# A change to a kernel

A Trainium2 kernel in raw Bass. Each change is traced through the code before it is run; then its result is given, and at the end why.

## The inputs

From the reference program:

~~~python
D_MODEL = 1024
BATCH = 1
SEQ = 512
DEPTH = 1
DEC_BATCH = 1
DEC_SEQ = 2048
PAST_LEN = 128
MIX_WIDTH = D_MODEL
FOURIER_WIDTH = D_MODEL // 2
N_FOURIER_GROUPS = 4
FOURIER_GROUP = FOURIER_WIDTH // N_FOURIER_GROUPS
HEAD_DIM = 64
N_HEADS = (MIX_WIDTH - FOURIER_WIDTH) // HEAD_DIM
N_KV_HEADS = 2
Q_PER_KV = N_HEADS // N_KV_HEADS
ATTN_WIDTH = N_HEADS * HEAD_DIM
KV_WIDTH = N_KV_HEADS * HEAD_DIM
IN_WIDTH = FOURIER_WIDTH + ATTN_WIDTH + 2 * KV_WIDTH
WINDOW = 128
BLOCK = 128
D_FF = 4 * D_MODEL
LN_EPS = 1e-5
DEEPNORM_ALPHA = (2.0 * DEPTH) ** 0.25
DEEPNORM_BETA = (8.0 * DEPTH) ** -0.25
NEG_BIG = -1e30
kernel_name = 'hymba_fnet_swa_alibi_deepnorm_encoder'
_drawn_inputs = setup_inputs
def setup_inputs(seed: int = 0) -> dict:
    key = jax.random.key(seed)
    ks = jax.random.split(key, 16)
    f32 = jnp.float32
    nrm = lambda k, shape, s: jax.random.normal(k, shape, f32) * s
    return {
        'x_prompt': nrm(ks[0], (BATCH, SEQ, D_MODEL), 1.0),
        'x_sample': nrm(ks[1], (DEC_BATCH, DEC_SEQ, D_MODEL), 1.0),
        'ln_emb_g': 1.0 + nrm(ks[2], (D_MODEL,), 0.02),
        'ln_emb_b': nrm(ks[3], (D_MODEL,), 0.02),
        'w_in': nrm(ks[4], (DEPTH, D_MODEL, IN_WIDTH), D_MODEL ** -0.5),
        'w_fourier': nrm(ks[5], (DEPTH, N_FOURIER_GROUPS, FOURIER_GROUP, FOURIER_GROUP), FOURIER_GROUP ** -0.5),
        'sink_logits': nrm(ks[6], (DEPTH, N_HEADS), 0.5),
        'w_out': nrm(ks[7], (DEPTH, MIX_WIDTH, D_MODEL), DEEPNORM_BETA * MIX_WIDTH ** -0.5),
        'ln_mix_g': 1.0 + nrm(ks[8], (DEPTH, D_MODEL), 0.02),
        'ln_mix_b': nrm(ks[9], (DEPTH, D_MODEL), 0.02),
        'w_ff1': nrm(ks[10], (DEPTH, D_MODEL, D_FF), D_MODEL ** -0.5),
        'w_ff2': nrm(ks[11], (DEPTH, D_FF, D_MODEL), DEEPNORM_BETA * D_FF ** -0.5),
        'ln_ffn_g': 1.0 + nrm(ks[12], (DEPTH, D_MODEL), 0.02),
        'ln_ffn_b': nrm(ks[13], (DEPTH, D_MODEL), 0.02),
    }
def setup_inputs(seed=0):
    import zlib
    import numpy as np
    out = dict(_drawn_inputs(seed))
    spreads = {}
    factors = {'ln_emb_b': 2.796,
     'sink_logits': 8.0,
     'ln_mix_g': 7.653,
     'ln_mix_b': 7.287,
     'ln_ffn_g': 8.284,
     'ln_ffn_b': 7.924}
    for name, (base, spread) in spreads.items():
        noise = np.random.default_rng([zlib.crc32(name.encode()), seed]).standard_normal(out[name].shape)
        drawn = base * np.exp(spread * noise) if base else spread * noise
        out[name] = __import__('jax').numpy.asarray(drawn.astype(out[name].dtype))
    for name, factor in factors.items():
        out[name] = (out[name] * factor).astype(out[name].dtype)
    return out
~~~

## The kernel

This version passes the check below. Parts that the changes do not touch are left out, as marked.

~~~python
import itertools
import math
from contextlib import ExitStack
import numpy as np
import concourse.bass as bass
from concourse import mybir
F32 = mybir.dt.float32
F32R = mybir.dt.float32r
ACT = mybir.ActivationFunctionType
ALU = mybir.AluOpType
P = 128
D = 1024
KT = D // P
SEQS = ((0, 512), (512, 2048))
TOK = sum(s for _, s in SEQS)
GRP = 512
NG = TOK // GRP
TPG = GRP // P
NT = TOK // P
FOUR = 512
NFG = 4
FOURIER_HALF = P // 2
HD = 64
NH = 8
# ... lines 25 to 29 left out
FROW = VROW + NKV * HD
UNITS = IN_W // P
# ... lines 32 to 34 left out
QSCALE = -1.0 / math.sqrt(HD)
# ... lines 36 to 49 left out
def split_mm(tensor, out, w_hi, w_lo, m_hi, m_lo, first, last, again=False):
# ... lines 51 to 56 left out
class Phase:
    def __init__(self, nc, ctx, phase, held):
        self.nc, self.ctx, self.phase, self.held, self.used = nc, ctx, phase, held, []
# ... lines 60 to 64 left out
    def sb(self, name, shape, dt=F32):
        return self.ctx.enter_context(self.nc.sbuf_tensor(f"{self.phase}_{name}", shape, dt))
    def ps(self, name, shape):
        return self.ctx.enter_context(self.nc.psum_tensor(f"{self.phase}_{name}", shape, F32))
    def sem(self, name):
        self.used.append(self.nc.alloc_semaphore(f"{self.phase}_{name}"))
        return self.used[-1]
# ... lines 72 to 78 stand in the diff
        al = Phase(nc, ctx, "a", held)
        x_nrm = place[:, 0:TPG * D].rearrange("p (j c) -> p j c", j=TPG)
        xg_own, gain, shift = (place[:, (TPG + i) * D:(TPG + i + 1) * D] for i in range(3))
        w_raw = place[:, (TPG + 3) * D:]
# ... lines 83 to 89 left out
        stage = al.sb("stage", [P, 4, GRP])
# ... lines 91 to 96 left out
        bank = al.ps("bank", [P, 8, 512])
# ... lines 98 to 105 left out
        x_ld, x_free = al.sems("x_ld", TPG), al.sem("x_free")
        stats_done, var_done, rstd_done = al.sem("stats_done"), al.sem("var_done"), al.sem("rstd_done")
        xn_ready = al.sem("xn_ready")
# ... lines 109 to 121 stand in the diff
            return len(range(s, UNITS, 4))
        block = al.block()
        @block.sync
        def _(sp):
# ... lines 126 to 146 left out
            def store_sums(g, j):
                sp.wait_ge(quad_done, 4 * g + j + 1)
                sp.sem_inc(passed, 1)
                sp.dma_start(t_d[bass.ds((4 * g + j) * P, P), :].rearrange("p (b c) -> p b c", b=4),
                             quad[:, j % 2, :, :]).then_inc(t_st[j % 2], 16)
# ... lines 152 to 155 left out
            def store_up(p):
                sp.wait_ge(quad_done, 4 * (NG - 1) + p + 1)
# ... lines 158 to 164 stand in the diff
                if more:
# ... lines 166 to 208 stand in the diff
                for j in range(TPG):
                    pool.wait_ge(x_free, (g - 1) * TPG + j + 1)
                    pool.dma_start(x_in[:, j, :], x[bass.ds(g * GRP + j * P, P), :]).then_inc(x_ld[j], 16)
# ... lines 212 to 231 left out
        def _(dve):
# ... lines 233 to 334 left out
            for i, (raw, hi, lo) in enumerate(first_tables):
# ... lines 336 to 338 left out
                dve.wait_ge(t_raw_ld[i], 16)
                dve.tensor_copy(hi, raw)
                dve.drain()
# ... lines 342 to 348 stand in the diff
                act.sem_inc(stage_st[s], 16)
            for j in range(TPG):
                act.sem_inc(xn_st[j], 16)
# ... lines 352 to 363 left out
            def body(g, first):
                early = 3 if first else KT
                if first:
                    for k in range(early):
                        w_high_rest(k)
                for k in range(KT):
                    act.wait_ge(turned, g * KT + KT + k + 1)
                    act.copy(xt_hi[:, k, :], bank[:, k, :]).then_inc(xt_hi_done, 1)
                if first:
                    for k in range(KT):
# ... lines 374 to 384 stand in the diff
                body(g, False)
        @block.tensor
        def _(pe):
            pe.sem_inc(turned, KT)
            pe.wait_ge(ident_in, 16)
            def body(g, first):
# ... lines 391 to 398 left out
                else:
                    pe.wait_ge(xn_ready, g * TPG + TPG)
                    for k in range(KT):
                        pe.wait_ge(stage_done, g * UNITS + (k + 9 if k < UNITS - 8 else k + 1))
                        for j in range(TPG):
# ... lines 404 to 419 stand in the diff
                                      xt_lo[:, k, :], k == 0, k == KT - 1)
                    mm.then_inc(proj_done, 1)
# ... lines 422 to 425 left out
    q, half = n // 4, n // 2
# ... lines 427 to 430 left out
    first, middle = (u[:, :, at] if len(u.shape) == 3 else u[:, at:at + 1] for at in (0, size // 2))
# ... lines 432 to 435 left out
def fold_short(dve, u_short, half_fold, ends, bias):
    size = SEQS[0][1]
    halves = half_fold.rearrange("p h (i s) -> p h i s", i=4)
    parts = ((slice(0, 2), ALU.subtract), (slice(2, 4), ALU.add))
    for tiles, op in parts:
        for h, (a, b, _) in enumerate(half_sums(u_short[:, tiles, :], size, op)):
            dve.tensor_tensor(halves[:, h, tiles, :], a, b, op)
    end_terms(dve, ends, bias, 0, u_short[:, 2:4, :], size)
    dve.drain()
    to = u_short.rearrange("p i t -> p (i t)")[:, 0:1024].rearrange("p (k i s) -> p k i s", k=2, i=4)
# ... lines 446 to 454 stand in the diff
    EVEN = COUNT * STEP
# ... lines 456 to 466 left out
    ENDS = {0: 0, 3: 2, 4: 3, 5: 4, 6: 5}
    with ExitStack() as ctx:
        al = Phase(nc, ctx, "b", held)
        chan, wf, in_ld = mixing
# ... lines 471 to 477 stand in the diff
        u_left = al.sb("u_left", [P, LONG + SHORT])
# ... lines 479 to 488 stand in the diff
        U_LD = {"sine0": 32, "sine1": 32, "left_short": 64, "left": 64, "cosine0": 16, "cosine1": 16}
        turned, z_hi_done, z_split = al.sem("turned"), al.sem("z_hi_done"), al.sem("z_split")
        mix_made, mix_done = al.sem("mix_made"), al.sem("mix_done")
# ... lines 492 to 500 stand in the diff
        def y_read(n, part):
            return ([(y_act, 2 * n + part + 1)] if n in BY_ACT else []) + (
# ... lines 503 to 506 left out
        def _(sp):
            tok0, size = SEQS[1]
            tok, tok_short = slice(tok0, tok0 + size), slice(SEQS[0][0], SEQS[0][0] + SHORT)
            def rows(at, count, cols):
                return proj_d[FROW + at:FROW + at + count, cols]
            def load_sines(i, u, loaded):
                for half in range(2):
                    sp.dma_start(u[half * HD:(half + 1) * HD, :], rows(FOUR // 2 + i * P + (1 - half) * HD, HD, tok)
                                 ).then_inc(loaded, 16)
            def load_left(cols, at, loaded):
                for g in range(NFG):
# ... lines 518 to 532 stand in the diff
            sp.wait_ge(short_act, NFG)
            sp.wait_ge(short_dve, NFG)
            sp.dma_start(heads_d[0:FOUR, tok_short].rearrange("(g c) t -> c g t", c=P),
                         out[0].rearrange("p (g t) -> p g t", t=SHORT)).then_inc(out_st[0], 16)
            for g in range(NFG):
# ... lines 538 to 549 stand in the diff
        @block.vector
        def _(dve):
            def fold(n):
                dve.wait_ge(u_ld[n], U_LD[units[n]])
                size = SHORT if is_short(n) else LONG
                q, u = size // 4, place[n][:, 0:size]
                cosine = not units[n].startswith("sine")
                dve.drain()
                for h, (a, b, op) in enumerate(half_sums(u, size, ALU.add if cosine else ALU.subtract)):
                    dve.tensor_tensor(half_fold[:, h, 0:q], a, b, op)
                if cosine:
                    end_terms(dve, ends, bias, ENDS[n], u, size)
                dve.drain()
                for kind in range(2):
                    dve.tensor_tensor(folds(n)[:, kind, :], half_fold[:, 0, 0:q], half_fold[:, 1, 0:q],
                                      ALU.add if cosine == (kind == 0) else ALU.subtract).then_inc(fold_done, 1)
            def table_low(i):
                hi, lo = tables[2 + i]
                dve.wait_ge(t_hi_done, i + 1)
                dve.tensor_tensor(lo, raw_tables[i], hi.bitcast(F32), ALU.subtract).then_inc(t_split, 1)
# ... lines 570 to 607 left out
            def mirrored_long(g):
# ... lines 609 to 615 stand in the diff
                                ).then_inc(long_dve, 1)
# ... lines 617 to 625 stand in the diff
            for n in range(2, N - 1):
                fold(n + 1)
# ... lines 628 to 635 left out
        def _(act):
# ... lines 637 to 639 left out
            def z_high(n):
                w = folds(n).shape[2]
                if n >= 2:
                    act.wait_ge(summed, 2 * (n - 1))
                for kind in range(2):
# ... lines 645 to 650 stand in the diff
# ... lines 651 to 693 left out
            def straight_long(g):
# ... lines 695 to 701 stand in the diff
                act.wait_ge(mixed_long, 2 * i + 2)
# ... lines 703 to 710 stand in the diff
            z_high(3)
# ... lines 712 to 722 left out
        def _(pe):
            def turn(n):
                if n:
# ... lines 726 to 733 stand in the diff
            def sums(n, part):
                if n > 1 or n and part:
                    for sem, count in y_read(n - 1, part):
# ... lines 737 to 801 left out
            for n in range(N):
# ... lines 803 to 808 left out
# ... lines 809 to 815 stand in the diff
    PT_BACK = (2, 2, 5, 3, 3, 3, 3, 3)
    with ExitStack() as ctx:
        al = Phase(nc, ctx, "c", held)
        k_raw, vt_raw, q_raw, snk, k_ld, v_ld, q_ld, snk_in = operands
        bias = al.sb("bias", [P, NH, 3 * P])
        ka = al.sb("ka", [P, NKV, TOK], F32R)
        kb = al.sb("kb", [P, NKV, TOK], F32R)
# ... lines 823 to 828 stand in the diff
        den = al.sb("den", [P, 2, NH])
        rden = al.sb("rden", [P, 2, NH])
# ... lines 831 to 837 stand in the diff
        pv = al.ps("pv", [P, 2, NH, HD])
# ... lines 839 to 844 left out
# ... lines 845 to 851 stand in the diff
        lasts = [(t + s) // P - 1 for t, s in SEQS]
# ... lines 853 to 880 left out
            def body(b, s, kbs, nxt):
                for h in range(NH):
                    before(b, s, h, nxt)
                    step(b, s, h, kbs, nxt)
# ... lines 885 to 889 left out
        passed, passed_pool, passed_dve = al.sem("passed"), al.sem("passed_pool"), al.sem("passed_dve")
        heads_v = heads_d[FOUR:, :].rearrange("(k p) t -> p k t", p=P)
        @block.sync
        def _(sp):
            sp.dma_start(bias[:], bias_d).then_inc(bias_in, 16)
            load_w_out(sp)
            def store(b, s, kbs, nxt):
                sp.wait_ge(ot_done, b + 1)
# ... lines 898 to 905 stand in the diff
                wait(pool, q_split, b - 1)
                load_queries(pool, b, s)
# ... lines 908 to 915 left out
            def body(b, s, kbs, nxt):
                if not isinstance(b, int) or b + 2 < NB:
                    load_q(b + 2, s)
# ... lines 919 to 924 stand in the diff
        def _(dve):
# ... lines 926 to 944 left out
            def denominators(b, s):
                dve.wait_ge(sink_exp, b + 1)
                dve.tensor_tensor(den[:, s, :], esum[:, s, :], esink[:, s, :], ALU.add)
                dve.drain()
                dve.reciprocal(rden[:, s, :], den[:, s, :])
# ... lines 950 to 955 stand in the diff
                                  ).then_inc(o_nrm_done, 1)
            def sink_minus_max(b, s):
                dve.drain()
# ... lines 959 to 1084 left out
    chan = np.zeros((P, NFG, 2, P))
    for g in range(NFG):
        c = np.array(fourier_channels(g))
        ends = c == 0
# ... lines 1089 to 1110 left out
def mix_rows(n):
# ... lines 1112 to 1119 stand in the diff
        yg = place2[:, 2 * D + 4 * P:4 * D + 4 * P].rearrange("p (s c) -> p s c", s=2)
        w_hi = al.sb("w_hi", [P, KT, D], F32R)
        w_lo = al.sb("w_lo", [P, KT, D], F32R)
        h_raw, xn, h_ld, xn_ld = first_tiles
        h_hi = al.sb("h_hi", [P, 2, KT, P], F32R)
# ... lines 1125 to 1131 stand in the diff
        mv = al.sb("mv", [P, 2, 2])
# ... lines 1133 to 1139 left out
        mix_done, y_done = al.sem("mix_done"), al.sem("y_done")
# ... lines 1141 to 1147 stand in the diff
        @block.sync
        def _(sp):
            sp.dma_start(gain, ln_g.partition_broadcast(P)).then_inc(const_in, 16)
            sp.dma_start(shift, ln_b.partition_broadcast(P)).then_inc(const_in, 16)
            for n in range(NT):
# ... lines 1153 to 1158 left out
                if n == 13:
                    load_w_first(sp)
            sp.wait_ge(mixed_done, NT // 2)
# ... lines 1162 to 1168 stand in the diff
                pool.wait_ge(h_split, n - 1)
                pool.dma_start(h_raw[:, n % 2, :, :], heads_v[:, :, mix_rows(n)]).then_inc(h_ld[n % 2], 16)
# ... lines 1171 to 1179 left out
                                   ).then_inc(rstd_done, 1)
# ... lines 1181 to 1186 stand in the diff
# ... lines 1187 to 1225 left out
        def _(dve):
# ... lines 1227 to 1230 left out
                                  ALU.subtract).then_inc(h_split, 1)
# ... lines 1232 to 1237 stand in the diff
                    add = dve.scalar_tensor_tensor(y[:, s, cols], xn[:, s, cols], ALPHA, mix[:, s, h, :],
# ... lines 1239 to 1282 left out
        def _(pe):
# ... lines 1284 to 1310 left out
            for n in range(2, NT):
                product(n)
# ... lines 1313 to 1319 stand in the diff
    BANK = {"P1": 0, "P2": 0, "P6": 1, "P7": 1, "P5": 2, "P3": 2, "P4": 3}
    with ExitStack() as ctx:
        al = Phase(nc, ctx, "u", held)
        x_hi = al.sb("x_hi", [P, NPROD, 4, 4, P], F32R)
        x_first, w_raw, x_first_ld, w_ld, (p1, u3, c22, h, h_sum) = first
        NFIRST = len(x_first_ld)
# ... lines 1326 to 1334 left out
        bank = al.ps("bank", [P, 2, 4, 512])
        x_ld = [*x_first_ld, *al.sems("x_ld", NPROD - NFIRST)]
# ... lines 1337 to 1347 left out
        passed = al.sem("passed")
        block = al.block()
        LAST = len(UP_GROUPS) - 1
# ... lines 1351 to 1381 left out
            def store_sums(g, n, p):
                size, col = UP_GROUPS[g][1], first_pair(g) * P
                sp.wait_ge(h_summed, n + 2)
                sp.sem_inc(passed, 1)
                sp.dma_start(h_d[3:7, bass.ds(p * P, P), col:col + size].rearrange("s p c -> p s c"),
                             h_sum[:, :, 0:size]).then_inc(h_sum_st, 16)
            def body(g, p, s, start, end):
                n = g * NP + p
                sp.wait_ge(wb_split, n + 1)
                sp.sem_inc(passed, 1)
                if (g or start) and not end:
                    load_w_sums(p + 1)
                elif end and g < LAST:
                    if g == 0:
                        sp.wait_ge(w_sum_st, 16 * (NP - 2))
                    load_w_sums(0)
                if not end:
                    if not (g == LAST and isinstance(p, int) and p == NP - 2):
                        load_w(n + 2, s, 0 if isinstance(p, int) and p == NP - 2 else p + 2)
                    else:
                        sp.wait_ge(h_st[11], 16 * (NP + 1))
                        load_down(sp, s)
                elif g < LAST:
                    load_w(n + 2, s, 1)
                else:
                    load_down(sp, s)
                if not start:
                    store_sums(g, n - 1, p - 1)
                elif g:
                    store_sums(g - 1, n - 1, NP - 1)
                for c in (11, 22, 21):
                    store_h(g, n, c, p)
                    if c == 11 and g == 0 and not start and not end:
                        store_w_sums(n + 1, p + 1)
            load_w_sums(0)
            pairs(sp, body)
        @block.gpsimd
# ... lines 1419 to 1424 stand in the diff
                    pool.dma_start(x_slot(x_lo, g, j), xb_d[q:first_pair(g + 1), :, j, :].rearrange("q p c -> p q c")
                                   ).then_inc(x_ld[j], 16)
# ... lines 1427 to 1523 left out
        def _(act):
# ... lines 1525 to 1591 left out
            for c in c_read:
                act.sem_inc(c_read[c], 1)
                if c != 12:
                    act.sem_inc(h_st[c], 16)
            act.sem_inc(h_summed, 1)
# ... lines 1597 to 1602 stand in the diff
            pairs(act, body)
# ... lines 1604 to 1661 left out
    LAST = len(UP_GROUPS) - 1
# ... lines 1663 to 1668 left out
        al = Phase(nc, ctx, "e", held)
# ... lines 1670 to 1685 left out
        bank = al.ps("bank", [P, 2, 4, 512])
        const_in, const_set = al.sem("const_in"), al.sem("const_set")
        h, h_sum, h_st, h_sum_st = last_pair
# ... lines 1689 to 1894 left out
def build(nc, d, s, y):
    held = []
    with ExitStack() as ctx:
        ident = ctx.enter_context(nc.sbuf_tensor("ac_ident", [P, P], F32))
        snk = ctx.enter_context(nc.sbuf_tensor("c_snk", [P, NH], F32))
        ctx.enter_context(nc.sbuf_tensor("pad", [P, 24], F32))
        vt_raw = ctx.enter_context(nc.sbuf_tensor("c_vt_raw", [P, TOK], F32))
        wf = vt_raw[:, 0:NFG * P].rearrange("p (g d) -> p g d", d=P)
        chan = vt_raw[:, NFG * P:3 * NFG * P].rearrange("p (g i r) -> p g i r", i=2, r=P)
        q_raw = ctx.enter_context(nc.sbuf_tensor("c_q_raw", [P, 2, NH, P], F32))
        k_raw = ctx.enter_context(nc.sbuf_tensor("c_k_raw", [P, NKV, TOK], F32))
        u_short = q_raw[:].rearrange("p s h t -> p (s h t)").rearrange("p (i t) -> p i t", t=SEQS[0][1])
        u_short_ld = nc.alloc_semaphore("b_u_short_ld")
        wide = [d[f"table{i}"].shape[1] for i in range(2)]
        keys_flat = k_raw[:].rearrange("p v t -> p (v t)")
        long_raw = [keys_flat[:, i * wide[1]:(i + 1) * wide[1]] for i in range(2)]
        table_raw = [keys_flat[:, 2 * wide[1]:2 * wide[1] + wide[0]], *long_raw, *long_raw]
        t_raw_ld = [nc.alloc_semaphore(f"b_t_raw_ld{i}") for i in range(5)]
        in_ld, snk_in, v_ld = (nc.alloc_semaphore(name) for name in ("b_in_ld", "c_snk_in", "c_v_ld"))
        k_ld = [nc.alloc_semaphore(f"c_k_ld{g}") for g in range(NG)]
# ... lines 1915 to 1918 left out
        def load_short_unit(sp):
            tok = slice(SEQS[0][0], SEQS[0][0] + SEQS[0][1])
            sines = s["proj"][FROW + FOUR // 2:FROW + FOUR, tok].rearrange("(i c) t -> c i t", c=P)
            for half in range(2):
                sp.dma_start(u_short[half * HD:(half + 1) * HD, 0:2, :], sines[(1 - half) * HD:(2 - half) * HD, :, :]
# ... lines 1924 to 1929 stand in the diff
        with ExitStack() as over:
            for i, width in enumerate((wide[0], wide[1], wide[1])):
                if i == 2:
                    at = 2 * (wide[0] + wide[1])
                    rest = over.enter_context(nc.sbuf_tensor("b_folding", [P, (TPG + 3) * D - at], F32))
                tile = over.enter_context(nc.sbuf_tensor(f"b_table{i}", [P, 2, width], F32R))
                split_tables.append((tile[:, 0, :], tile[:, 1, :]))
        half_fold = rest[:, 0:1024].rearrange("p (h s) -> p h s", h=2)
        ends, bias = (rest[:, 1024 + i * 12:1036 + i * 12].rearrange("p (e k) -> p e k", k=2) for i in range(2))
        parts = ctx.enter_context(ExitStack())
        place_ab = parts.enter_context(nc.sbuf_tensor("ab_place", [P, (TPG + 3) * D + 4 * IN_W], F32))
# ... lines 1941 to 1950 stand in the diff
                    tok = slice(g * GRP, (g + 1) * GRP)
# ... lines 1952 to 1956 left out
            def load_queries(pool, b, slot=None):
                slot = b if slot is None else slot
# ... lines 1959 to 1966 stand in the diff
            keys = k_raw[:].rearrange("p v t -> p (v t)")
            w_raw = [tile.rearrange("p (b c) -> p b c", b=4) for tile in (
# ... lines 1969 to 1972 left out
# ... lines 1973 to 1978 stand in the diff
                                 ).then_inc(w_ld[p], 16)
            def load_x_first(pool):
# ... lines 1981 to 1983 left out
            with ExitStack() as mixing:
# ... lines 1985 to 1994 left out
                def load_w_out(sp):
                    for k in range(KT):
# ... lines 1997 to 2005 stand in the diff
            raw_first = [tile.rearrange("p b c -> p (b c)")[:, half * D:(half + 1) * D] for tile in w_raw for half in range(2)]
# ... lines 2007 to 2013 stand in the diff
# ... lines 2014 to 2039 left out
~~~

## The check

Each version is built for the chip and then run in the instruction-level simulator with its race detector on. The run must end, and the outputs must be finite and agree with the reference within bounds. A version can fail by a data race, a semaphore race, a deadlock, NaN or inf, wrong values, a read of memory that it has not written, or a refusal by the build. The simulator fills memory that was never written with NaN and refuses most reads of bytes that still belong to an earlier tile.

## Change 1, to the kernel above

~~~diff
--- before.py
+++ after.py
@@ -72,7 +72,7 @@
     def sems(self, name, n):
         return [self.sem(f"{name}{i}") for i in range(n)]
 def embed_project(nc, held, x, ln_g, ln_b, w_in, ident, ident_d, xn_d, proj_d, w2_d, t_d, w1_d, ws_d, k_raw, place, load_mixing,
-                  load_short_unit, load_table, short_parts):
+                  load_short_unit, load_sine_unit, load_table, stage_st, short_parts):
     FC = 3 * P
     REST = IN_W - FC
     with ExitStack() as ctx:
@@ -109,13 +109,15 @@
         xn_st = al.sems("xn_st", TPG)
         turned, xt_hi_done, xt_done = al.sem("turned"), al.sem("xt_hi_done"), al.sem("xt_done")
         proj_done, stage_done = al.sem("proj_done"), al.sem("stage_done")
-        stage_st = al.sems("stage_st", 4)
         quad_ld, quad_done, t_st = al.sems("quad_ld", 2), al.sem("quad_done"), al.sems("t_st", 2)
         quad = w_raw[:, 0:2 * 4 * 512].rearrange("p (s b c) -> p s b c", s=2, b=4)
         passed = al.sem("passed")
-        first_tables, u_short, u_short_ld, t_raw_ld, (half_fold, ends, bias) = short_parts
-        tables_split = al.sem("tables_split")
+        first_tables, u_short, u_short_ld, u_sine, sine_folds, u_sine_ld, t_raw_ld, (half_fold, ends, bias) = short_parts
+        tables_split, short_folded = al.sem("tables_split"), al.sem("short_folded")
         PLAIN = FROW - FC
+        def order(first):
+            sines = FROW // P + 2
+            return list(range(UNITS)) if first else [sines, sines + 1, *range(FROW // P, sines), *range(FROW // P)]
         def folded(k):
             return xg[k // 2 % 2][:, k % 2 * FOUR:(k % 2 + 1) * FOUR]
         def uses(s):
@@ -158,7 +160,7 @@
                 to = ws_d[p * P:(p + 1) * P, :].rearrange("p (l h c) -> p l h c", l=2, h=2)
                 for h in range(2):
                     sp.dma_start(to[:, :, 1 - h, :], quad[:, p, 2 * h:2 * h + 2, :]).then_inc(t_st[p], 16)
-            def body(g, more):
+            def body(g, more, first=False):
                 for j in range(TPG):
                     sp.wait_ge(xn_ready, g * TPG + j + 1)
                     sp.dma_start(xn_d[bass.ds(g * GRP + j * P, P), :], x_nrm[:, j, :]).then_inc(xn_st[j], 16)
@@ -166,43 +168,47 @@
                     load_quad(g, 0)
                     load_quad(g, 1)
                 else:
+                    for slot in range(4):
+                        sp.wait_ge(stage_st[slot], uses(slot) * 16 + 16)
+                    load_short_unit(sp)
                     for i in range(3):
                         load_table(sp, i)
                     load_up(0)
                     load_up(1)
-                for m in (1, 0, *range(2, UNITS)):
-                    if m:
-                        sp.wait_ge(stage_done, g * UNITS + UNITS + m + 1)
-                    sp.dma_start(proj_d[m * P:(m + 1) * P, bass.ds(g * GRP, GRP)], stage[:, m % 4, :]
-                                 ).then_inc(stage_st[m % 4], 16)
-                    if not more and m == 2:
-                        for slot in range(4):
-                            sp.wait_ge(stage_st[slot], uses(slot) * 16 + 16)
-                        load_short_unit(sp)
-                    if not more and m in (6, UNITS - 1):
-                        i = 3 if m == 6 else 4
-                        sp.wait_ge(tables_split, i - 1)
-                        load_table(sp, i)
-                    if more and m in (5, UNITS - 1):
-                        for j in (0, 1) if m == 5 else (2, 3):
-                            store_sums(g, j)
-                    if not more and m == 5:
+                rows = order(first)
+                for i in (1, 0, *range(2, UNITS)):
+                    m = rows[i]
+                    if i:
+                        sp.wait_ge(stage_done, g * UNITS + UNITS + i + 1)
+                        sp.sem_inc(passed, 1)
+                    sp.dma_start(proj_d[m * P:(m + 1) * P, bass.ds(g * GRP, GRP)], stage[:, i % 4, :]
+                                 ).then_inc(stage_st[i % 4], 16)
+                    if not more and i == 3:
                         store_up(0)
                         store_up(1)
-                    if more and m == 5:
+                    if not more and i in (4, 7):
+                        sp.wait_ge(tables_split, i // 4 + 1)
+                        load_table(sp, i // 4 + 2)
+                    if not more and i == 5:
+                        sp.wait_ge(stage_st[0], 16 * (uses(0) * (NG - 1) + 2))
+                        sp.wait_ge(short_folded, 1)
+                        load_sine_unit(sp)
+                    if more and i in (5, UNITS - 1):
+                        for j in (0, 1) if i == 5 else (2, 3):
+                            store_sums(g, j)
+                    if more and i == 5:
                         load_quad(g, 2)
                         load_quad(g, 3)
             sp.wait_ge(w_split, 2 * KT)
             sp.wait_ge(w_folded, KT)
-            with sp.Fori(0, NG - 1) as g:
+            body(0, True, True)
+            with sp.Fori(1, NG - 1) as g:
                 body(g, True)
             body(NG - 1, False)
             for s in range(2):
                 sp.wait_ge(t_st[s], 16 * (2 * (NG - 1) + 3))
             for j in range(TPG):
                 sp.wait_ge(xn_st[j], 16 * (NG + 1))
-            for s in range(4):
-                sp.wait_ge(stage_st[s], 16 * (uses(s) * NG + 1))
         @block.gpsimd
         def _(pool):
             def load_x(g):
@@ -342,7 +348,9 @@
                 dve.tensor_tensor(lo, raw, hi.bitcast(F32), ALU.subtract).then_inc(tables_split, 1)
                 if i == 1:
                     dve.wait_ge(u_short_ld, 48)
-                    fold_short(dve, u_short, half_fold, ends, bias)
+                    fold_short(dve, u_short, half_fold, ends, bias).then_inc(short_folded, 1)
+            dve.wait_ge(u_sine_ld, 64)
+            fold_sine(dve, u_sine, half_fold, sine_folds)
         @block.scalar
         def _(act):
             for s in range(4):
@@ -374,11 +382,11 @@
                         w_high_four(k)
                         if k + early < KT:
                             w_high_rest(k + early)
-                for m in range(UNITS):
-                    act.wait_ge(proj_done, g * UNITS + m + 1)
-                    act.wait_ge(stage_st[m % 4], g * (16 * uses(m % 4)) + (m // 4) * 16 + 16)
+                for i, m in enumerate(order(first)):
+                    act.wait_ge(proj_done, g * UNITS + i + 1)
+                    act.wait_ge(stage_st[i % 4], g * (16 * uses(i % 4)) + (i // 4) * 16 + 16)
                     is_q = m < KROW // P
-                    act.mul(stage[:, m % 4, :], bank[:, m % 8, :], QSCALE if is_q else 1.0
+                    act.mul(stage[:, i % 4, :], bank[:, i % 8, :], QSCALE if is_q else 1.0
                             ).then_inc(stage_done, 1)
             body(0, True)
             with act.Fori(1, NG) as g:
@@ -404,16 +412,16 @@
                             mm = pe.transpose(bank[:, k, j * P:(j + 1) * P], x_nrm[:, j, k * P:(k + 1) * P],
                                               ident[:])
                         mm.then_inc(turned, 1)
-                for m in range(UNITS):
-                    out = bank[:, m % 8, :]
-                    if m >= 8:
-                        pe.wait_ge(stage_done, g * UNITS + UNITS + m - 7)
+                for i, m in enumerate(order(first)):
+                    out = bank[:, i % 8, :]
+                    if i >= 8:
+                        pe.wait_ge(stage_done, g * UNITS + UNITS + i - 7)
                     for k in range(KT):
                         if first and m in (0, FC // P):
                             pe.wait_ge(w_split, (KT if m else 0) + k + 1)
                         if first and m == FROW // P:
                             pe.wait_ge(w_four_split, k + 1)
-                        if m == 0:
+                        if i == 0:
                             pe.wait_ge(xt_done, g * KT + k + 1)
                         cols = slice(m * P, (m + 1) * P)
                         mm = split_mm(pe, out, w_hi[:, k, cols], w_lo[:, k, cols], xt_hi[:, k, :],
@@ -446,9 +454,19 @@
     for kind in range(2):
         for tiles, op in parts:
             op = op if kind == 0 else {ALU.add: ALU.subtract, ALU.subtract: ALU.add}[op]
-            dve.tensor_tensor(to[:, kind, tiles, :], halves[:, 0, tiles, :], halves[:, 1, tiles, :], op)
-def fourier(nc, held, proj_d, mixing, ident, u_short, short_table, tables, raw_tables, t_ld, folding, heads_d, load_keys_values,
-            load_queries):
+            last = dve.tensor_tensor(to[:, kind, tiles, :], halves[:, 0, tiles, :], halves[:, 1, tiles, :], op)
+    return last
+def fold_sine(dve, u, half_fold, to):
+    q = SEQS[1][1] // 4
+    low, high = u
+    dve.drain()
+    dve.tensor_tensor(half_fold[:, 0, :], low[:, 1:q + 1], high[:, 2 * q - 1:q - 1:-1], ALU.subtract)
+    dve.tensor_tensor(half_fold[:, 1, :], low[:, 2 * q - 1:q - 1:-1], high[:, 1:q + 1], ALU.subtract)
+    dve.drain()
+    for kind in range(2):
+        dve.tensor_tensor(to[:, kind, :], half_fold[:, 0, :], half_fold[:, 1, :], ALU.add if kind else ALU.subtract)
+def fourier(nc, held, proj_d, mixing, ident, u_short, sine_folds, short_table, tables, raw_tables, t_ld, folding, heads_d, stage_st,
+            out_st, load_keys_values, load_queries):
     SHORT, LONG = (size for _, size in SEQS)
     ODD, HALF = 512, LONG // 8
     COUNT, WIDE, STEP = even_columns(LONG)
@@ -471,7 +489,6 @@
         half_fold, ends, bias = folding
         t_last = al.sb("t_last", [P, 2, 2, W], F32R)
         tables = [*tables, *((t_last[:, i, 0, :], t_last[:, i, 1, :]) for i in range(2))]
-        heads_more = [al.sb(f"heads{i}", [P, LONG]) for i in range(2)]
         z_hi = al.sb("z_hi", [P, 2, 2, 512], F32R)
         z_lo = al.sb("z_lo", [P, 2, 2, 512], F32R)
         u_a, u_b = al.sb("u_a", [P, LONG]), al.sb("u_b", [P, LONG])
@@ -479,10 +496,11 @@
         y_short = al.sb("y_short", [P, NFG, EVEN0 + ODD0])
         y_long = al.sb("y_long", [P, NFG, EVEN + ODD])
         mix = al.sb("mix", [P, NFG, 2, P])
+        heads_more = [al.sb(f"heads{i}", [P, LONG]) for i in range(2)]
         bank = al.ps("bank", [P, 8, 512])
         u_cos0, u_flat = u_short, u_short.rearrange("p i t -> p (i t)")
-        place = [u_flat, u_a[:], u_b[:], u_left[:, LONG:], u_left[:, 0:LONG], u_flat, u_a[:]]
-        out = [heads_more[0][:], heads_more[1][:], u_b[:], u_left[:, 0:LONG], heads_more[0][:]]
+        place = [u_flat, None, u_b[:], u_left[:, LONG:], u_left[:, 0:LONG], u_flat, u_a[:]]
+        out = [heads_more[0][:], u_b[:], u_left[:, 0:LONG], heads_more[0][:], heads_more[1][:]]
         t_hi_done, t_split = al.sem("t_hi_done"), al.sem("t_split")
         left_zero, fold_done = al.sem("left_zero"), al.sem("fold_done")
         u_ld = [None, *al.sems("u_ld", N - 1)]
@@ -492,9 +510,12 @@
         summed, y_act, y_dve, y_zero = al.sem("summed"), al.sem("y_act"), al.sem("y_dve"), al.sem("y_zero")
         mixed_short, short_act, short_dve = al.sem("mixed_short"), al.sem("short_act"), al.sem("short_dve")
         mixed_long, long_act, long_dve = al.sem("mixed_long"), al.sem("long_act"), al.sem("long_dve")
-        out_st = al.sems("out_st", 5)
         block = al.block()
+        def stores(slot):
+            return 16 * (len(range(slot, UNITS, 4)) * NG + 1)
         def folds(n):
+            if n == 1:
+                return sine_folds
             return place[n][:, 0:2 * (ODD0 if units[n] == "left_short" else 512)].rearrange("p (k s) -> p k s", k=2)
         def is_short(n):
             return units[n] in ("short", "left_short")
@@ -518,15 +539,17 @@
                     slot = 0 if g < 2 else 32
                     sp.dma_start(u_left[LEFT_ROW[g]:LEFT_ROW[g] + 1, at:at + cols.stop - cols.start],
                                  rows(FOUR // 2 + g * HD + slot, 1, cols)).then_inc(loaded, 16)
-            load_sines(0, u_a, u_ld[1])
+            for slot in range(4):
+                sp.wait_ge(stage_st[slot], stores(slot) - 32)
             load_sines(1, u_b, u_ld[2])
             sp.wait_ge(left_zero, 1)
             load_left(tok_short, LONG, u_ld[3])
             load_left(tok, 0, u_ld[4])
-            sp.wait_ge(turned, 2 * 0 + 2)
+            sp.dma_start(u_a[:], rows(P, P, tok)).then_inc(u_ld[6], 16)
+            sp.wait_ge(turned, 2 * 1 + 2)
             sp.dma_start(u_flat, rows(0, P, tok)).then_inc(u_ld[5], 16)
-            sp.wait_ge(turned, 2 * 1 + 2)
-            sp.dma_start(u_a[:], rows(P, P, tok)).then_inc(u_ld[6], 16)
+            for slot in range(4):
+                sp.wait_ge(stage_st[slot], stores(slot))
             sp.wait_ge(mix_made, 2)
             sp.wait_ge(t_split, 2)
             load_keys_values(sp)
@@ -538,12 +561,14 @@
                 sp.wait_ge(long_act, 2 * g + 2)
                 sp.wait_ge(long_dve, 2 * g + 2)
                 sp.dma_start(heads_d[g * P:(g + 1) * P, tok], out[1 + g]).then_inc(out_st[1 + g], 16)
-            for slot in range(5):
+            for slot in range(4):
                 sp.wait_ge(out_st[slot], 16)
         @block.gpsimd
         def _(pool):
             pool.memset(u_left[:], 0.0).then_inc(left_zero, 1)
             pool.memset(y_short[:, :, WIDE0:EVEN0], 0.0).then_inc(y_zero, 1)
+            for slot in range(4):
+                pool.wait_ge(stage_st[slot], stores(slot))
             pool.wait_ge(turned, 2 * 5 + 2)
             for b in range(2):
                 load_queries(pool, b)
@@ -609,7 +634,7 @@
                 i, to = 2 * g + 1, out[1 + g]
                 b = mix_bank(i)
                 dve.wait_ge(mixed_long, 2 * i + 1)
-                if g == 3:
+                if g == 2:
                     dve.wait_ge(out_st[0], 16)
                 dve.tensor_copy(to[:, LONG - 2:LONG - 2 * WIDE:-2], bank[:, b, 1:WIDE])
                 dve.tensor_copy(to[:, LONG - 2 * WIDE:LONG // 2:-2], bank[:, b + 1, 0:LONG // 4 - WIDE]
@@ -617,9 +642,8 @@
                 dve.wait_ge(mixed_long, 2 * i + 2)
                 dve.tensor_copy(to[:, LONG - 1:LONG // 2:-2], bank[:, b + 2, 0:ODD]).then_inc(long_dve, 1)
             z_low(0)
-            fold(1)
+            table_low(0)
             z_low(1)
-            table_low(0)
             table_low(1)
             take_cosines_short()
             fold(2)
@@ -645,6 +669,8 @@
                     act.wait_ge(turned, 2 * n + kind + 1)
                     act.copy(z_hi[:, n % 2, kind, 0:w], bank[:, kind, 0:w]).then_inc(z_hi_done, 1)
             def copy_mix():
+                for slot in range(4):
+                    act.wait_ge(stage_st[slot], stores(slot))
                 for i in range(2):
                     act.wait_ge(mix_made, i + 1)
                     act.copy(mix[:, 2 * i:2 * i + 2, :, :].rearrange("p g m d -> p (g m d)"), bank[:, 5 + i, :]
@@ -695,7 +721,7 @@
                 i, to = 2 * g, out[1 + g]
                 b = mix_bank(i)
                 act.wait_ge(mixed_long, 2 * i + 1)
-                if g == 3:
+                if g == 2:
                     act.wait_ge(out_st[0], 16)
                 act.copy(to[:, 0:2 * WIDE - 1:2], bank[:, b, 0:WIDE])
                 act.copy(to[:, 2 * WIDE:LONG // 2 + 1:2], bank[:, b + 1, 0:LONG // 4 + 1 - WIDE]).then_inc(long_act, 1)
@@ -703,8 +729,8 @@
                 act.copy(to[:, 1:LONG // 2:2], bank[:, b + 2, 0:ODD]).then_inc(long_act, 1)
             z_high(0)
             table_high(0)
+            z_high(1)
             table_high(1)
-            z_high(1)
             take_sines_short()
             z_high(2)
             take_sines(1)
@@ -726,8 +752,8 @@
                     pe.wait_ge(z_split, 2 * n)
                 count = folds(n).shape[2] // P
                 for kind in range(2):
-                    if n:
-                        pe.wait_ge(fold_done, 2 * (n - 1) + kind + 1)
+                    if n > 1:
+                        pe.wait_ge(fold_done, 2 * (n - 2) + kind + 1)
                     for i in range(count):
                         mm = pe.transpose(bank[:, kind, i * P:(i + 1) * P], folds(n)[:, kind, i * P:(i + 1) * P], ident[:])
                     mm.then_inc(turned, 1)
@@ -809,7 +835,7 @@
                 if n == 5:
                     mix_short()
             mix_long()
-def attend(nc, held, bias_d, ident, operands, load_queries, heads_d, load_w_out, load_first_heads):
+def attend(nc, held, bias_d, ident, operands, load_queries, heads_d, fourier_st, ot_st, load_w_out, load_first_heads):
     AHEAD = {"scores": 6, "bias": 5, "exp": 4, "turn": 3, "high": 2, "rest": 1, "values": 0}
     NB = NT
     PT_BANK = (0, 1, 2, 0, 1, 2, 0, 1)
@@ -823,6 +849,7 @@
         v_rows = al.sb("v_rows", [P, NB, NKV, HD])
         qs = al.sb("qs", [P, 2, NH, P], F32R)
         prob = al.sb("prob", [P, 4, 3 * P])
+        neg_sink = al.sb("neg_sink", [P, NH])
         nmax = al.sb("nmax", [P, 2, NH])
         esink = al.sb("esink", [P, 2, NH])
         esum = al.sb("esum", [P, 2, NH])
@@ -831,7 +858,6 @@
         p_t = al.sb("p_t", [P, 4, 3 * P])
         o_nrm = al.sb("o_nrm", [P, 2, NH, HD])
         ot = al.sb("ot", [P, 2, 4, P])
-        neg_sink = al.sb("neg_sink", [P, NH])
         sc = al.ps("sc", [P, 2, 512])
         pt = al.ps("pt", [P, 3, 512])
         tr = al.ps("tr", [P, 4, P])
@@ -845,7 +871,7 @@
         pt_done, p_t_done = al.sem("pt_done"), al.sem("p_t_done")
         pv_done, sink_arg, sink_exp = al.sem("pv_done"), al.sem("sink_arg"), al.sem("sink_exp")
         o_nrm_done = al.sem("o_nrm_done")
-        tr_done, ot_done, ot_st = al.sem("tr_done"), al.sem("ot_done"), al.sems("ot_st", 2)
+        tr_done, ot_done = al.sem("tr_done"), al.sem("ot_done")
         block = al.block()
         FIRST, MID, LAST = (1, 2), (0, 1, 2), (0, 1)
         firsts = [t // P for t, _ in SEQS]
@@ -898,8 +924,6 @@
                 sp.sem_inc(passed, 1)
                 sp.dma_start(heads_v[:, :, bass.ds(b * P, P)], ot[:, s, :, :]).then_inc(ot_st[s], 16)
             blocks(sp, store)
-            for s in range(2):
-                sp.wait_ge(ot_st[s], 16 * (NB // 2))
         @block.gpsimd
         def _(pool):
             def load_q(b, s):
@@ -919,6 +943,7 @@
                 if not isinstance(b, int) or b + 2 < NB:
                     round_q(b + 2, s)
             blocks(pool, body)
+            pool.wait_ge(fourier_st, 16)
             pool.wait_ge(ot_st[0], 16 * 3)
             load_first_heads(pool)
         @block.vector
@@ -950,6 +975,8 @@
                 dve.drain()
             def normalise(b, s):
                 wait(dve, tr_done, b - 1)
+                if isinstance(b, int) and b == 0:
+                    dve.wait_ge(fourier_st, 16)
                 dve.wait_ge(pv_done, b * NH + NH)
                 dve.tensor_tensor(o_nrm[:, s, :, :], pv[:, s, :, :],
                                   rden[:, s, :].unsqueeze(2).to_broadcast([P, NH, HD]), ALU.mult
@@ -1112,8 +1139,8 @@
     g, q, half = pair_of(n // 2)[0], pair_of(n // 2)[1], n % 2
     tok0 = UP_GROUPS[g][0] + half * UP_GROUPS[g][1] + q * P
     return slice(tok0, tok0 + P)
-def mix_out(nc, held, xn_d, heads_d, ln_g, ln_b, ident, place, place2, w_ld, x1_d, xb_d, first_tiles, load_x_first,
-            load_w_first):
+def mix_out(nc, held, xn_d, heads_d, ln_g, ln_b, ident, place, place2, w_ld, x1_d, xb_d, first_tiles, ot_st, mixed_st,
+            load_x_first, load_w_first):
     with ExitStack() as ctx:
         al = Phase(nc, ctx, "d", held)
         gain, shift, b12 = place2[:, 0:D], place2[:, D:2 * D], place2[:, 2 * D:2 * D + 4 * P]
@@ -1125,7 +1152,7 @@
         h_lo = al.sb("h_lo", [P, 2, KT, P], F32R)
         y = al.sb("y", [P, 2, D])
         x1 = al.sb("x1", [P, 2, D])
-        mixed = place[:, 0:2 * 7 * 4 * P].rearrange("p (s j c) -> p s j c", s=2, j=7)
+        mixed = place[:, KT * D - 2 * 7 * 4 * P:].rearrange("p (s j c) -> p s j c", s=2, j=7)
         eps = al.sb("eps", [P, 1])
         mhalf = al.sb("mhalf", [P, 1])
         stats = al.sb("stats", [P, 2, 2, 6])
@@ -1141,7 +1168,6 @@
         stats_done, var_done, rstd_done = al.sem("stats_done"), al.sem("var_done"), al.sem("rstd_done")
         x1_done, x1_st = al.sem("x1_done"), al.sems("x1_st", 2)
         turned, quarters_done, mixed_done = al.sem("turned"), al.sem("quarters_done"), al.sem("mixed_done")
-        mixed_st = al.sems("mixed_st", 2)
         heads_v = heads_d.rearrange("(k p) t -> p k t", p=P)
         w_raw = [place[:, k * D:(k + 1) * D] for k in range(KT)]
         block = al.block()
@@ -1162,7 +1188,7 @@
             sp.dma_start(xb_d[NT // 2 - 1], mixed[:, (NT // 2 - 1) % 2, :, :]).then_inc(mixed_st[(NT // 2 - 1) % 2], 16)
             for s in range(2):
                 sp.wait_ge(x1_st[s], 16 * (NT // 2))
-                sp.wait_ge(mixed_st[s], 16 * (NT // 4))
+            sp.wait_ge(mixed_st[0], 16 * (NT // 4))
         @block.gpsimd
         def _(pool):
             def load_heads(n):
@@ -1181,6 +1207,8 @@
             pool.memset(eps[:], EPS).then_inc(const_set, 1)
             pool.memset(mhalf[:], -0.5).then_inc(const_set, 1)
             pool.wait_ge(const_set, 2)
+            for s in range(2):
+                pool.wait_ge(ot_st[s], 16 * (NT // 2))
             for n in range(NT):
                 if n + 2 < NT:
                     load_heads(n + 2)
@@ -1232,6 +1260,9 @@
             def norm(n):
                 s = n % 2
                 dve.wait_ge(mix_done, n + 1)
+                if n == 0:
+                    for slot in range(2):
+                        dve.wait_ge(ot_st[slot], 16 * (NT // 2))
                 dve.wait_ge(xn_ld[s], 16 * (n // 2 + 1))
                 for h in range(2):
                     cols = slice(h * 512, (h + 1) * 512)
@@ -1313,7 +1344,7 @@
                 transpose(n - 2)
             transpose(NT - 2)
             transpose(NT - 1)
-def mlp_up(nc, held, xb_d, w1_d, ws_d, h_d, first, h_st, h_sum_st, load_down):
+def mlp_up(nc, held, xb_d, w1_d, ws_d, h_d, first, xb_st, h_st, h_sum_st, load_down):
     NP = FF // (2 * P)
     NPROD = len(UP_ORDER)
     W_SLOT = {"A11": (0, 0), "A12": (0, 1), "S1": (0, 2), "S2": (0, 3), "A22": (1, 0), "S3": (1, 1), "S4": (1, 2)}
@@ -1419,6 +1450,8 @@
         def _(pool):
             for g in range(len(UP_GROUPS)):
                 q = first_pair(g)
+                if g == LAST:
+                    pool.wait_ge(xb_st, 16 * (NT // 4))
                 for j in range(0 if g else NFIRST, NPROD):
                     if g:
                         pool.wait_ge(prod_done, (g * NP - 1) * NPROD + j + 1)
@@ -1597,6 +1630,7 @@
             act.sem_inc(h_sum_st, 16)
             x_high(0, 1)
             wa_high_sum(0, 0, 0)
+            act.wait_ge(xb_st, 16 * (NT // 4))
             x_high(0, 2)
             wb_high(0, 0)
             x_high(0, 3)
@@ -1924,6 +1958,18 @@
                              ).then_inc(u_short_ld, 16)
             sp.dma_start(u_short[:, 2:4, :], s["proj"][FROW:FROW + FOUR // 2, tok].rearrange("(i c) t -> c i t", c=P)
                          ).then_inc(u_short_ld, 16)
+        u_sine_ld = nc.alloc_semaphore("b_u_sine_ld")
+        stage_st = [nc.alloc_semaphore(f"a_stage_st{slot}") for slot in range(4)]
+        queries_flat = q_raw[:].rearrange("p s h t -> p (s h t)")
+        u_sine = (queries_flat[:, 1024:2048], vt_raw[:, TOK - 1024:TOK])
+        sine_folds = queries_flat[:, 1024:2048].rearrange("p (k s) -> p k s", k=2)
+        def load_sine_unit(sp):
+            for half in range(2):
+                for part in range(2):
+                    tok = SEQS[1][0] + part * 1024
+                    sp.dma_start(u_sine[part][half * HD:(half + 1) * HD, :],
+                                 s["proj"][FROW + FOUR // 2 + (1 - half) * HD:FROW + FOUR // 2 + (2 - half) * HD, tok:tok + 1024]
+                                 ).then_inc(u_sine_ld, 16)
         def load_table(sp, i):
             sp.dma_start(table_raw[i], d["table1"][(i - 1) * P:i * P, :] if i else d["table0"]).then_inc(t_raw_ld[i], 16)
         split_tables = []
@@ -1941,10 +1987,11 @@
         folding = (half_fold, ends, bias)
         first_tables = [(raw, *split) for raw, split in zip(table_raw, split_tables)]
         embed_project(nc, held, d["x"], d["ln_emb_g"], d["ln_emb_b"], d["w_in"], ident, d["ident"], s["x_norm"], s["proj"],
-                      d["w_ff2"], s["t"], d["w_ff1"], s["ws"], k_raw, place_ab, load_mixing, load_short_unit, load_table,
-                      (first_tables, u_short, u_short_ld, t_raw_ld, folding))
+                      d["w_ff2"], s["t"], d["w_ff1"], s["ws"], k_raw, place_ab, load_mixing, load_short_unit, load_sine_unit, load_table,
+                      stage_st, (first_tables, u_short, u_short_ld, u_sine, sine_folds, u_sine_ld, t_raw_ld, folding))
         with ExitStack() as stages:
             q_ld = [nc.alloc_semaphore(f"c_q_ld{slot}") for slot in range(2)]
+            out_st = [nc.alloc_semaphore(f"b_out_st{i}") for i in range(5)]
             q_view = s["proj"][0:KROW, :].rearrange("(h d) t -> d h t", d=HD)
             def load_keys_values(sp):
                 for g in range(NG):
@@ -1959,8 +2006,8 @@
                 for half in range(2):
                     pool.dma_start(q_raw[half * HD:(half + 1) * HD, slot, :, :], q_view[:, :, bass.ds(b * P, P)]
                                    ).then_inc(q_ld[slot], 16)
-            fourier(nc, held, s["proj"], (chan, wf, in_ld), ident, u_short, split_tables[0], split_tables[1:], long_raw,
-                    t_raw_ld[3:], folding, s["heads"], load_keys_values, load_queries)
+            fourier(nc, held, s["proj"], (chan, wf, in_ld), ident, u_short, sine_folds, split_tables[0], split_tables[1:], long_raw,
+                    t_raw_ld[3:], folding, s["heads"], stage_st, out_st, load_keys_values, load_queries)
             parts.close()
             x_more = stages.enter_context(nc.sbuf_tensor("u_x_first", [P, 3, 4 * 512], F32))
             x_first = [x_more[:, j, :] for j in range(3)]
@@ -1973,6 +2020,8 @@
             x_ld = [nc.alloc_semaphore(f"u_x_first_ld{j}") for j in range(3)]
             w_ld = [nc.alloc_semaphore(f"u_w_ld{slot}") for slot in range(2)]
             w_out_ld = [nc.alloc_semaphore(f"d_w_ld{k}") for k in range(KT)]
+            ot_st = [nc.alloc_semaphore(f"c_ot_st{slot}") for slot in range(2)]
+            mixed_st = [nc.alloc_semaphore(f"d_mixed_st{slot}") for slot in range(2)]
             def load_w_first(sp):
                 for p in range(2):
                     sp.dma_start(w_raw[p], d["w_ff1"][p * P:(p + 1) * P, :].rearrange("p (b c) -> p b c", b=4)
@@ -1997,9 +2046,9 @@
                         sp.dma_start(place[:, k * D:(k + 1) * D], d["w_out"][k * P:(k + 1) * P, :]
                                      ).then_inc(w_out_ld[k], 16)
                 attend(nc, held, d["bias"], ident, (k_raw, vt_raw, q_raw, snk, k_ld, v_ld, q_ld, snk_in), load_queries,
-                       s["heads"], load_w_out, load_first_heads)
+                       s["heads"], out_st[4], ot_st, load_w_out, load_first_heads)
                 mix_out(nc, held, s["x_norm"], s["heads"], d["ln_mix_g"], d["ln_mix_b"], ident, place, keys, w_out_ld,
-                        s["x1"], s["xb"], (h_raw, xn, h_ld, xn_ld), load_x_first, load_w_first)
+                        s["x1"], s["xb"], (h_raw, xn, h_ld, xn_ld), ot_st, mixed_st, load_x_first, load_w_first)
             h_st = {c: nc.alloc_semaphore(f"u_h{c}_st") for c in (11, 21, 22)}
             h_sum_st = nc.alloc_semaphore("u_h_sum_st")
             op_ld = [nc.alloc_semaphore(f"e_op_ld{slot}") for slot in range(8)]
@@ -2007,7 +2056,7 @@
             def load_down(sp, slot):
                 for n in (2 * slot, 2 * slot + 1):
                     load_step(sp, (0, 0, n), raw_first[n], op_ld[n], s["h"], d["w_ff2"], s["t"])
-            mlp_up(nc, held, s["xb"], d["w_ff1"], s["ws"], s["h"], (x_first, w_raw, x_ld, w_ld, small), h_st, h_sum_st,
+            mlp_up(nc, held, s["xb"], d["w_ff1"], s["ws"], s["h"], (x_first, w_raw, x_ld, w_ld, small), mixed_st[1], h_st, h_sum_st,
                    load_down)
         mlp_down(nc, held, s["x1"], s["h"], d["w_ff2"], s["t"], d["ln_ffn_g"], d["ln_ffn_b"], y, raw_first, op_ld,
                  (*small[3:], h_st, h_sum_st))
~~~

### Trace

1. Hunks, in order.
- `embed_project`: takes `load_sine_unit`, `stage_st`; new `short_folded`, `u_sine`, `sine_folds`, `order(first)`.
- Its sync queue: stage and row indices split into `i` and `m`; group 0 is peeled; table, short and sine loads move; the final `stage_st` waits go.
- Its vector queue: `fold_short` increments `short_folded`, then `fold_sine` follows.
- Its scalar queue: unit loop over `order(first)`, with `stage[:, i % 4, :]` and `bank[:, m % 8, :]`.
- Its tensor queue: same order, `out = bank[:, i % 8, :]`.
- `fourier`: `place[1]` is None, `folds(1)` is `sine_folds`, output buffers are reassigned, `stores(slot)` waits appear, `heads_more` is allocated last.
- `attend`: `neg_sink` moves; `fourier_st` waits in two queues; the final `ot_st` waits leave.
- `mix_out`: `mixed` starts at column 1024 of `place`; `ot_st` waits; `mixed_st[1]` is no longer awaited at the end.
- `mlp_up`: `xb_st` waits before `x_high(0, 2)` and before the last group's loads.
- `build`: semaphores and views for these.

2. Numbers. IN_WIDTH = 512 + 512 + 256 = 1280, so UNITS = 10. FROW is 1280 - 512 = 768, FROW // P = 6, and NG = 2560 / 512 = 5. `order(True)` is 0..9. `order(False)`: `sines` = 8, giving [8, 9, 6, 7, 0, 1, 2, 3, 4, 5], each unit once.

3. Does the stage ring still pair with its stores? The scalar queue writes slot `i % 4` after `stage_st[i % 4] >= g*16*uses + (i // 4)*16 + 16`, and the sync queue stores slot `i % 4` to row block `rows[i]`. uses = 3, 3, 2, 2. At i = 4, g = 1, slot 0 needs 48 + 16 + 16 = 80: the 16 preset, three stores of group 0 and the i = 0 store of group 1. Counts agree, and both queues use the same order, so SBUF stage slots and DRAM rows match.

4. Is the sine load late enough? Unit 8 sits at i = 0, slot 0. The wait is `16 * (uses(0) * (NG - 1) + 2)` = 16 × 14 = 224: preset 1, 12 stores from groups 0 to 3, and i = 0 of group 4. It reads rows 1024..1151, which is unit 8, tokens 512..2559. Its queue-view half was read by `fold_short`, and `sp.wait_ge(short_folded, 1)` covers that. The `vt_raw` half starts at 2560 - 1024 = 1536, exactly where `chan` ends (3·4·128). Closed.

5. Is `fold_sine` safe in place? It writes `sine_folds`, which is `low`'s storage, after `half_fold` has been written and a `dve.drain()`. Each tensor has 512 columns: `low[:, 1:513]` and `high[:, 1023:511:-1]` both count 512. Both sides stay within 1024. Closed.

6. Do the tensor and scalar queues agree on PSUM banks? Tensor: `for i, m in enumerate(order(first)): out = bank[:, i % 8, :]`. Scalar: `act.mul(stage[:, i % 4, :], bank[:, m % 8, :], ...)`.
- Group 0: i = m, so banks agree.
- Group 1, i = 0, m = 8: written bank 0, read bank 0. i = 1, m = 9: bank 1 for both.
- Group 1, i = 2, m = 6: product in bank 2, scalar reads bank 6.
- i = 3, m = 7: written 3, read 7.
- i = 4, m = 0: written 4, read 0. i = 5, m = 1: written 5, read 1.
- i = 9, m = 5: written 1, read 5.
From i = 2 on, each read takes a bank other than the one just filled.

7. What orders the wrong read at i = 2 against bank 6's next write? The scalar queue waits `proj_done >= 10 + 3`, so it may read bank 6 after the third product. The tensor queue writes bank 6 at i = 6. Its waits between are `xt_done` only for `i == 0`, the `w_split` and `w_four_split` waits only under `first`, and `stage_done` only for `i >= 8`. Nothing makes the tensor queue wait for the scalar's third `stage_done`. The read of bank 6 and the matmuls into bank 6 are therefore unordered. The same holds for bank 7 at i = 3.

8. Could a later wait cover the other cases? At i = 8 the tensor queue writes bank 0 after `stage_done >= g*UNITS + UNITS + 1`, which is the scalar's i = 0. The scalar reads bank 0 again at i = 4, so that pair is open too. Across groups, the transpose into bank 5 waits `g * UNITS + 6`, the previous group's i = 5, yet the scalar reads bank 5 at i = 9. These are open pairs as well. The Trainium skill's page on PSUM says the hardware does not arbitrate two engines on one bank and quadrant, and that a collision raises an error and can return wrong data.

9. What values result if timing keeps them apart? At i = 2 of group 1, bank 6 holds the transposed input copied earlier into `xt_hi`, so row block 6 of `proj_d` would receive x rather than the projection. These are finite wrong values, met only when outputs are compared. Bank 6 has been written by then, so no unwritten read arises there.

10. `fourier`. `out[3]` is `heads_more[0]`, reused after the short store; the copies at `g == 2` wait `out_st[0]`. `out[4]` is `heads_more[1]`, whose store is left to `attend`, which waits `fourier_st` before `normalise(0)` and before `load_first_heads`. `turn(1)` follows the earlier phase, and `fold_done` shifts to `2 * (n - 2)`, consistent with `fold(1)` removed. `stores(slot)` for slot 0 is 16 × 16 = 256, and the first wait subtracts 32, leaving out the last two stores. For slot 0 the stores of units 0 and 4 of the last group are query and key rows, not Fourier rows. Slots 2 and 3 likewise omit only i = 2, 6 and i = 3, 7 of the last group. But i = 2 and i = 3 carry units 6 and 7, and slot 2's third-from-last store belongs to group 3.

11. Correction of the count in step 10: for slot 2, uses = 2, so the total is 16 × 11 and minus 32 omits i = 2 and i = 6 of group 4. The loads directly after it read unit 9 and single rows from FOUR // 2 upward (units 8, 9), at i = 0 and 1. The load of `rows(P, P, tok)` reads unit 7, stored at i = 3. Slot 3's wait leaves that store uncovered at face value, unless the scalar's earlier `stage_st[3]` wait at i = 7 covers it: that wait, 4·32 + 16 + 16 = 160, includes i = 3, and the sync queue issued i = 7 after `stage_done` of i = 7. That orders the i = 3 store before the load. Unit 6 closes the same way through i = 6.

12. `mix_out` and `mlp_up`. `mixed` now spans columns 1024..8191 of `place`; the waits around its first write are left out. `xb_st` guards the late loads. No space sum is at risk, since buffers are only reordered.

13. Weighing. The bank mismatch of steps 6 to 8 occurs in group 1 on every schedule, as the first changed group. Its unordered bank accesses come before any output comparison, so a race report is expected first; wrong values are the fallback.

Verdict before the run: it fails with a data race (chance of passing: 2 in 100).

### Result

The version failed with a data race.

~~~text
RaceCondition: Single-core race (core 0)
WRITE(c_k_raw) without proper synchronization with prior op WRITE(c_k_raw) that updates b_t_raw_ld3 to 16, but this WRITE only waited on b_t_raw_ld3 >= 0. Both are SDMA packets (numbered per (queue, engine) ring, over the whole run, in the order their producers registered them): prior is packets on HWDGE queue of SP (qSPDynamicHW) engines 0,1,2,3,4,5,6,7,8,9,10,11,12,13,14,15 (#135 on engine 0); current is packets on HWDGE queue of SP (qSPDynamicHW) engines 0,1,2,3,4,5,6,7,8,9,10,11,12,13,14,15 (#143 on engine 0): same ring (engine 0), but no packet from #135 up to (not including) #143 carries [cut]
Prior Instruction I-386 :  SP DMACopy wait:S[a_tables_split]>=2 out=[dt.float32@c_k_raw_set:[[5120, 128], [1, 2112]]] in=[dt.float32@table1_set+540672:[[2112, 128], [1, 2112]]] queue=qSPDynamicHW mode=Copy oob_is_err=True cce_op=AluOpType.bypass single_packet=False ant_dge_precooked=True  update:S[b_t_raw_ld3]+=16
Current Instruction I-403 :  SP DMACopy wait:S[a_tables_split]>=2 out=[dt.float32@c_k_raw_set:[[5120, 128], [1, 2112]]] in=[dt.float32@table1_set+540672:[[2112, 128], [1, 2112]]] queue=qSPDynamicHW mode=Copy oob_is_err=True cce_op=AluOpType.bypass single_packet=False ant_dge_precooked=True  update:S[b_t_raw_ld3]+=16
~~~

## Trying a fix

The message names two SP copies of the same rows of `table1` into the same part of `c_k_raw`. I-386 and I-403 both wait for `a_tables_split` >= 2 and both raise `b_t_raw_ld3`; the later one waited on that semaphore only for >= 0. The message's tail is cut. The rewritten branch `if not more and i in (4, 7)` takes both numbers from `i // 4`, which is 1 for 4 and for 7. Table 3 is therefore loaded twice and table 4 never, where the old lines gave waits 2 and 3 for tables 3 and 4. A repair must yield 1 and 2, as `i // 3` does; waiting on `b_t_raw_ld3` would leave table 4 missing. The message names no PSUM bank, and the `act.mul` line quoted in step 6 does not occur in the failing version.

~~~diff
--- before.py
+++ after.py
@@ -188,6 +188,6 @@
                         store_up(1)
                     if not more and i in (4, 7):
-                        sp.wait_ge(tables_split, i // 4 + 1)
-                        load_table(sp, i // 4 + 2)
+                        sp.wait_ge(tables_split, i // 3 + 1)
+                        load_table(sp, i // 3 + 2)
                     if not more and i == 5:
                         sp.wait_ge(stage_st[0], 16 * (uses(0) * (NG - 1) + 2))
~~~

At i = 4 table 3 follows two splits, and at i = 7 table 4 follows three, so each raw slot is overwritten only after its last reader. The vector queue can likely reach the third split without the store at i = 7, so no cycle arises. Table 4 then raises its own semaphore, which `fourier` receives through `t_raw_ld[3:]`. The remaining risk is a hidden fault in the shortened `stage_st` waits or the moved buffers, whose layout rests partly on left-out lines. Chance of passing: 72 in 100.

The patched version passed the check.

The run confirms that the two changed index expressions were the whole fault for this check; the patched version was not run on a chip. The patch cures it: table 4 is now loaded, and the wait for the third split is the order its buffer needs. Nothing of the change is given up, and the check asked for no other mending. The forecast's remaining doubts about `stage_st` and the moved buffers were not borne out.

## Why change 1 failed

The Trainium skill's DMA page says the same queue does not order two DMAs; only the completion semaphore does. Before the change, the explicit choice `i = 3 if m == 6 else 4` protected these lines.

The duplicate writes carry equal bytes, so the reported pair alone would probably be harmless. A chip is still harmed: nothing raises `t_raw_ld[4]`, so the later phase likely hangs at its wait (left out), or uses table 2's bytes (not run).

The trace in hindsight. Right outcome, wrong cause: the trace reported a PSUM race, while the fault is a doubled DMA into `c_k_raw`. Step 1 noted that table loads move, but no step evaluated `i // 4 + 2` at 4 and 7. Steps 1 and 6 are false in "bank[:, m % 8, :]": the scalar queue reads `bank[:, i % 8, :]`, the bank the tensor queue writes. Step 7's "may read bank 6 after the third product" is bank 2; steps 8 and 9 fall with it, as does step 13's "bank mismatch". The patched version runs those same bank lines and passes, and a mismatch in group 1 would have come before the reported loads of group 4. That pass also settles, for the check, the `fourier` and `mix_out` doubts in steps 10 to 12, which rested partly on left-out lines.

To carry over. When a change replaces an explicit choice of index by arithmetic on a loop variable, evaluate it at each value that enters the branch and check that each value still selects the source, destination, semaphore and wait count that the explicit choice gave.
